# A change to a kernel

A Trainium2 kernel in Tile for eight cores. Each change is traced through the code before it is run; then its result is given, and at the end why.

## The inputs

From the reference program:

~~~python
D_MODEL = 1024
BATCH = 1
SEQ = 2048
DEPTH = 2
GRID_W = 64
CTX_LEN = 256
BRANCH_W = D_MODEL // 4
D_MIX = 4 * BRANCH_W
MLA_V_DIM = 64
MLA_HEADS = BRANCH_W // MLA_V_DIM
MLA_NOPE_DIM = 64
MLA_ROPE_DIM = 32
MLA_QK_DIM = MLA_NOPE_DIM + MLA_ROPE_DIM
MLA_Q_RANK = 192
MLA_KV_RANK = 128
GQA_HEAD_DIM = 64
GQA_HEADS = BRANCH_W // GQA_HEAD_DIM
GQA_KV_HEADS = GQA_HEADS // 2
CHUNK = 128
CM_GROUPS = 4
CM_GDIM = BRANCH_W // CM_GROUPS
FNET_GROUPS = 4
Q_BLOCK = 128
ROPE_THETA = 10000.0
EPS = 1e-6
IN_SPLITS = (
    MLA_Q_RANK, MLA_KV_RANK, MLA_ROPE_DIM, BRANCH_W,
    GQA_HEADS * GQA_HEAD_DIM, GQA_KV_HEADS * GQA_HEAD_DIM, GQA_KV_HEADS * GQA_HEAD_DIM, BRANCH_W,
    BRANCH_W, BRANCH_W, BRANCH_W,
    BRANCH_W, BRANCH_W,
)
IN_WIDTH = sum(IN_SPLITS)
SPLIT_IDX = tuple(sum(IN_SPLITS[: i + 1]) for i in range(len(IN_SPLITS) - 1))
kernel_name = "hybrid_parallel_groups_mla_gqa_gmlp_fnet_dit"
_drawn_inputs = setup_float32
def setup_float32(seed: int = 0) -> dict:
    key = jax.random.key(0)
    ks = jax.random.split(key, 24)
    f32 = jnp.float32
    def nrm(k, shape, scale):
        return jax.random.normal(k, shape, f32) * scale
    def gain(k, shape):
        return 1.0 + 0.02 * jax.random.normal(k, shape, f32)
    L, D = DEPTH, D_MODEL
    return {
        "x": nrm(ks[0], (BATCH, SEQ, D), 1.0),
        "c": nrm(ks[1], (BATCH, D), 1.0),
        "ctx": nrm(ks[2], (BATCH, CTX_LEN, D), 1.0),
        "c_ctx": nrm(ks[3], (D,), 1.0),
        "norm_g": gain(ks[4], (L, D)),
        "w_mod": nrm(ks[5], (L, D, 3 * D), 0.5 * D ** -0.5),
        "b_mod": nrm(ks[6], (L, 3 * D), 0.02),
        "w_in": nrm(ks[7], (L, D, IN_WIDTH), D ** -0.5),
        "mla_q_norm": gain(ks[8], (L, MLA_Q_RANK)),
        "mla_w_uq": nrm(ks[9], (L, MLA_Q_RANK, MLA_HEADS * MLA_QK_DIM), MLA_Q_RANK ** -0.5),
        "mla_kv_norm": gain(ks[10], (L, MLA_KV_RANK)),
        "mla_w_ukv": nrm(ks[11], (L, MLA_KV_RANK, MLA_HEADS * (MLA_NOPE_DIM + MLA_V_DIM)), MLA_KV_RANK ** -0.5),
        "mla_qn": gain(ks[12], (L, MLA_QK_DIM)),
        "mla_kn": gain(ks[13], (L, MLA_QK_DIM)),
        "gqa_qn": gain(ks[14], (L, GQA_HEAD_DIM)),
        "gqa_kn": gain(ks[15], (L, GQA_HEAD_DIM)),
        "cm_ln_g": gain(ks[16], (L, BRANCH_W)),
        "cm_ln_b": nrm(ks[17], (L, BRANCH_W), 0.02),
        "cm_w_s": nrm(ks[18], (L, CM_GROUPS, CHUNK, CHUNK), CHUNK ** -0.5),
        "cm_b_s": gain(ks[19], (L, CM_GROUPS, CHUNK)),
        "fnet_w": nrm(ks[20], (L, BRANCH_W, BRANCH_W), BRANCH_W ** -0.5),
        "w_out": nrm(ks[21], (L, D_MIX, D), D_MIX ** -0.5),
    }
def setup_float32(seed=0):
    import zlib
    import numpy as np
    out = dict(_drawn_inputs(seed))
    spreads = {}
    factors = {'ctx': 8.0,
     'c_ctx': 8.0,
     'norm_g': 7.781,
     'b_mod': 2.866,
     'mla_q_norm': 21.376,
     'mla_w_uq': 5.269,
     'mla_kv_norm': 24.051,
     'mla_qn': 8.0,
     'mla_kn': 8.0,
     'gqa_qn': 8.0,
     'gqa_kn': 8.0,
     'cm_ln_g': 8.0,
     'cm_ln_b': 8.0,
     'cm_b_s': 8.0}
    for name, (base, spread) in spreads.items():
        noise = np.random.default_rng([zlib.crc32(name.encode()), seed]).standard_normal(out[name].shape)
        drawn = base * np.exp(spread * noise) if base else spread * noise
        out[name] = __import__('jax').numpy.asarray(drawn.astype(out[name].dtype))
    for name, factor in factors.items():
        out[name] = (out[name] * factor).astype(out[name].dtype)
    return out
def setup_inputs():
    return {k: jnp.asarray(v).astype(jnp.bfloat16) for k, v in setup_float32(0).items()}
~~~

## The kernel

This version passes the check below. Parts that the changes do not touch are left out, as marked.

~~~python
import contextlib
import numpy as np
import ml_dtypes
import concourse.bass as bass
from concourse import mybir
from concourse.libnrt import PhysicalAddress
from concourse.replica_groups import get_dma_mask_from_physical, logical_to_physical_core_id
BF = mybir.dt.bfloat16
F32 = mybir.dt.float32
HF = mybir.dt.float16
ALU = mybir.AluOpType
ACTF = mybir.ActivationFunctionType
# ... lines 13 to 17 left out
VW = 646
# ... lines 19 to 34 left out
def _consts():
    off, parts = {}, []
    pos = 0
    def add(name, a):
# ... lines 39 to 43 left out
        parts.append(b)
    add("ident", np.eye(128))
# ... lines 46 to 109 left out
def kernel(tc, ins, outs):
    nc = tc.nc
    ins = {k: v[tuple(slice(None) for _ in v.shape)] for k, v in ins.items()}
# ... lines 113 to 130 left out
    ):
# ... lines 132 to 135 left out
        ring = {"m": 0, "free": [0, 1, 2]}
        banks = {}
        def A(shape=(128, 512), dt=F32, hold=False):
            i = ring["free"].pop(0)
            t = ps.tile(list(shape), dt, name="psa", offset=2048 * i)
            if hold:
                banks[id(t)] = i
            else:
                ring["free"].append(i)
            return t
        def rel(t):
            ring["free"].append(banks.pop(id(t)))
# ... lines 148 to 153 left out
        def after(ins_, prev, sync=True):
# ... lines 155 to 199 left out
        def load_w(l, names, W):
            ds_ = []
            for nm in names:
# ... lines 203 to 206 left out
                ds_.append(d_)
            return ds_
        def load_w4(l, W, part):
# ... lines 210 to 212 left out
            for a, b in (((512, 768),), ((0, 512), (768, 1024)))[part]:
                out.append(dma(out=W["w4"][:, :, a:b], in_=ins["w_in"][l, :, 1120 + a : 1120 + b].rearrange("(k p) c -> p k c", p=128)))
# ... lines 215 to 233 left out
        W0, mix = {}, {}
        def C(nm, n, p=128, p_lo=0):
            return cb[p_lo:p, off[nm] : off[nm] + n]
        ident = C("ident", 128)
        ones = C("ones", 128)
        nc.scalar.preload_act_table_set("natural_log_exp_and_others")
        cps = A((128, 1024), BF)
        nc.tensor.transpose(out=cps[:, 0:16], in_=vc0[:, :], identity=C("ident", 16, 16))
# ... lines 242 to 257 left out
        def mod_vec(l):
            mp = A()
# ... lines 260 to 265 left out
        def amod(l):
            for cnd in range(2):
                nc.vector.scalar_tensor_tensor(
                    out=Amod[:, l, cnd, :], in0=modc[l][:, 8:16, cnd], scalar=1.0, in1=vcg[:, 8 * l : 8 * l + 8], op0=ALU.add, op1=ALU.mult
# ... lines 270 to 272 left out
        def mod_rows():
            tp = A()
            nc.tensor.transpose(out=tp[0:6, 0:128], in_=mods[:, 0, :], identity=idf[:])
# ... lines 276 to 281 left out
        def mod_cols():
            tp = A()
            for R in range(8):
                nc.tensor.transpose(out=tp[:, 6 * R : 6 * R + 6], in_=mrows[:, R, :], identity=idf[0:6, 0:6])
# ... lines 286 to 293 left out
        tabm = cst.tile([96, 2, NT], F32, name="tabms")
        dma(out=tabm[:], in_=tm_d[bass.ds(pid, 1), :, :].rearrange("o p (a t) -> (o p) a t", a=2))
        xT = cst.tile([128, 8, NT], F32, name="xT")
        for k2 in range(4):
            tpx = A((128, 2, 512), BF)
            for kk in range(2):
                k = 2 * k2 + kk
                for h in range(2):
                    nc.tensor.transpose(out=tpx[:, kk, h * 128 : h * 128 + 128], in_=xin[:, h, k * 128 : k * 128 + 128], identity=ident)
                nc.tensor.transpose(out=tpx[:, kk, 256:288], in_=cin[:, k * 128 : k * 128 + 128], identity=C("ident", 32, 32))
            if k2 % 2:
                nc.scalar.copy(xT[:, 2 * k2 : 2 * k2 + 2, :], tpx[:, :, 0:NT])
            else:
                nc.vector.tensor_copy(xT[:, 2 * k2 : 2 * k2 + 2, :], tpx[:, :, 0:NT])
        norm = {"ss": PV()}
        banks[id(norm["ss"])] = 7
        for k2 in range(4):
            sq = st.tile([128, 2, NT], BF, name="sq0", tag="sq0", bufs=4)
            xk2 = xT[:, 2 * k2 : 2 * k2 + 2, :]
            if k2 % 2:
                nc.vector.tensor_mul(sq[:], xk2, xk2)
            else:
                nc.scalar.activation(sq[:], xk2, ACTF.Square)
            for kk in range(2):
                nc.tensor.matmul(norm["ss"][:, 0:NT], lhsT=ones, rhs=sq[:, kk, :], start=k2 + kk == 0, stop=k2 + kk == 4)
        cps = A((128, 1024), BF)
        nc.tensor.transpose(out=cps[:, 0:16], in_=vrg[:, :], identity=C("ident", 16, 16))
        nc.vector.tensor_copy(vcg[:], cps[:, 0:16])
        mod_cols()
        amod(0)
        cps = A((128, 1024), BF)
        nc.tensor.transpose(out=cps[:, 0:64], in_=vr[:, :], identity=C("ident", 64, 64))
        nc.vector.tensor_copy(vc_[:], cps[:, 0:64])
        dma(out=wm[:, 1], in_=ins["w_mod"][1].rearrange("(k p) c -> p k c", p=128))
        Kall = cst.tile([128, 8, 6, NT], HF, name="Kall", tag="Kall")
        Call = nc.dram_tensor("Call", [32, 8, VW + 256], BF, kind="Internal")
        load_w(0, ["w2"], W0)
        load_w4(0, W0, 0)
        dma(out=Kall[96:128].rearrange("p r h t -> p (r h t)"), in_=ki_d[:])
        lng = cst.tile([128, 2, 256], BF, name="lng")
        dma(out=lng[:], in_=ins["cm_ln_g"].partition_broadcast(128))
        lnb = cst.tile([128, 2, 256], BF, name="lnb")
        dma(out=lnb[:], in_=ins["cm_ln_b"].partition_broadcast(128))
        p0 = (pid % 4) * 32
        cbz = cst.tile([128, 4, 128], BF, name="cbz")
        nc.gpsimd.memset(cbz[:], 0.0)
        dma(out=cbz[0:2], in_=ins["cm_b_s"].rearrange("l (j g) p -> g (l j) p", g=2))
        cbc = cst.tile([128, 2, 2, 32], BF, name="cbcz")
        nc.gpsimd.memset(cbc[:], 0.0)
        for g in range(2):
            dma(out=cbc[g : g + 1, :, g, :], in_=ins["cm_b_s"][0:1, :, bass.ds(p0, 32)].rearrange("o (j g) p -> o j g p", g=2)[:, :, g, :])
        vnz = cst.tile([128, 2, 4, 128], BF, name="vnz")
        nc.gpsimd.memset(vnz[:], 0.0)
        load_w(0, ["w3", "w5"], W0)
        dfc = cst.tile([128, 2, 64], BF, name="dfcs")
        dma(out=dfc[:], in_=dfc_d[bass.ds(pid, 1), :, :].rearrange("o p (a t) -> (o p) a t", a=2))
        st_es.close()
        wk = es.enter_context(tc.sbuf_pool(name="wk", bufs=2, reuse_waits="tile"))
        cws = wk.tile([128, 8, 128], BF, name="cws", tag="t10", bufs=1)
        dma(out=cws[:], in_=ins["cm_w_s"].rearrange("l g p q -> p (l g) q"))
        cwc = wk.tile([32, 4, 128], BF, name="cwc", tag="att", bufs=1)
        dma(out=cwc[:], in_=ins["cm_w_s"][0, :, bass.ds(p0, 32), :].rearrange("g p q -> p g q"))
        hot_np = np.zeros((8, 128, 2), np.float32)
        for r in range(8):
            hot_np[r, :, r // 4] = 1
# ... lines 359 to 380 stand in the diff
            nc.scalar.activation(sq[:], xT[:, k, :], ACTF.Square)
            norm["sq", k] = sq
        def sumsq_mm(k):
            if k == 0:
                norm["ss"] = A(hold=True)
            nc.tensor.matmul(norm["ss"][:, 0:NT], lhsT=ones, rhs=norm.pop(("sq", k))[:], start=k == 0, stop=k == 7)
        def layer(l, W):
            last = l == 1
            NQ = 256 if last else NT
            def gcol(i, n=128, lo=0):
                return vc_[lo:n, i : i + 1]
            sm = 96.0 ** -0.5
            sg = 64.0 ** -0.5
            gq = cst.tile([128, 2], F32, name=f"gq{l}", tag="gq")
            nc.vector.tensor_scalar_mul(gq[:, 0:1], gcol(38 + l), sm)
            nc.vector.tensor_scalar_mul(gq[:, 1:2], gcol(42 + l), sg)
            rx = wk.tile([128, NT], F32, name="rx", tag="rx", bufs=1)
            nc.scalar.activation(rx[:], norm["ss"][:, 0:NT], ACTF.Ln, bias=EPS, scale=1.0 / 1024)
            nc.scalar.activation(rx[:], rx[:], ACTF.Exp, scale=-0.5)
            rel(norm["ss"])
            ring["free"] = [0, 1, 2]
            hx = wk.tile([128, 8, NT], HF, name="hx", tag="hx", bufs=1)
            def proj(dst, w, c0, M, n=NT):
                for k in range(8):
                    nc.tensor.matmul(dst, lhsT=w[:, k, c0 : c0 + M], rhs=hx[:, k, 0:n], start=k == 0, stop=k == 7)
            pA = A()
            pBC = MM()
            for k in range(8):
                tx = wk.tile([128, NT], F32, name="tx", tag="tx", bufs=3)
                nc.vector.tensor_mul(tx[:], xT[:, k, :], rx[:])
                Ax, sx = Amod[:, l, 0, k : k + 1], modc[l][:, k, 0:1]
                Ac, sc_ = Amod[:, l, 1, k : k + 1], modc[l][:, k, 1:2]
                nc.scalar.activation(hx[:, k, 0:256], tx[:, 0:256], ACTF.Identity, bias=sx, scale=Ax)
                nc.vector.tensor_scalar(hx[:, k, 256:288], tx[:, 256:288], Ac, sc_, op0=ALU.mult, op1=ALU.add)
                for dst, w, c0, M in ((pBC[:, 0:NT], "w0", 128, 128), (pBC[0:96, 512 : 512 + NT], "w0", 256, 96), (pA[:, 0:NT], "w0", 0, 128)):
                    nc.tensor.matmul(dst, lhsT=W[w][:, k, c0 : c0 + M], rhs=hx[:, k, :], start=k == 0, stop=k == 7)
            def hn_s(P, m, n, gain, tabx, s):
                g = dict(P=P, m=m, n=n)
                g["tab"] = tab = wk.tile([P, 2, m, NT], HF, name="tab", tag="pt", bufs=3)
                g["sq"] = wk.tile([P, m, NT], BF, name="sqh", tag="sq", bufs=2)
                nc.scalar.activation(g["sq"][:, :, 0:n], s, ACTF.Square)
                for i in range(2):
                    nc.vector.scalar_tensor_tensor(out=tab[:, i, :, 0:n], in0=s, scalar=gain, in1=tabx[:, i, 0:n].unsqueeze(1).broadcast_to([P, m, n]), op0=ALU.mult, op1=ALU.mult)
                return g
            def hn_n(g):
                P, m, n = g["P"], g["m"], g["n"]
                g["rs"] = wk.tile([P, m, NT], F32, name="rs_", tag="rs_", bufs=2)
                for j in range(m):
                    p = A()
                    nc.tensor.matmul(p[:, 0:n], lhsT=C("ones", 128, P) if P == 96 else C("oblk", 128), rhs=g["sq"][:, j, 0:n], start=True, stop=True)
                    nc.scalar.activation(g["rs"][:, j, 0:n], p[0:P, 0:n], ACTF.Ln, bias=EPS, scale=1.0 / (96 if P == 96 else 64))
                nc.scalar.activation(g["rs"][:, :, 0:n], g["rs"][:, :, 0:n], ACTF.Exp, scale=-0.5)
            def hn_r(g, out):
                P, m, n, tab = g["P"], g["m"], g["n"], g["tab"]
                rot = MM()[0:P, :].rearrange("p (m t) -> p m t", m=2)
                for j in range(m):
                    nc.tensor.matmul(rot[:, j, 0:n], lhsT=C("ident", P, P), rhs=tab[:, 0, j, 0:n], start=True, stop=False)
                    nc.tensor.matmul(rot[:, j, 0:n], lhsT=C("rtm", 96, 96) if P == 96 else C("rtg", 128), rhs=tab[:, 1, j, 0:n], start=False, stop=True)
                out(rot[:, 0:m, 0:n], g["rs"][:, :, 0:n])
            sqkv = wk.tile([128, NT], BF, name="sqkv", tag="sqs")
            nc.scalar.activation(sqkv[64:128], pBC[64:128, 0:NT], ACTF.Square)
            nc.scalar.activation(sqkv[0:64], pBC[0:64, 512 : 512 + NT], ACTF.Square)
            pk2 = MM()
            def k2_half(a):
                for k in range(a, a + 4):
# ... lines 446 to 451 left out
            sskv = A()
# ... lines 453 to 458 left out
            nc.vector.scalar_tensor_tensor(out=ckvn[64:128], in0=pBC[64:128, 0:NT], scalar=gcol(32 + l, 128, 64), in1=rkv[64:128], op0=ALU.mult, op1=ALU.mult)
            nc.vector.scalar_tensor_tensor(out=ckvn[0:64], in0=pBC[0:64, 512 : 512 + NT], scalar=gcol(32 + l, 64), in1=rkv[0:64], op0=ALU.mult, op1=ALU.mult)
            gk2 = hn_s(128, 1, NT, gcol(44 + l), tabg, pk2[:].rearrange("p (m t) -> p m t", m=2)[:, 0:1, 0:NT])
            sqcq = wk.tile([128, 2, NT], BF, name="sqcq", tag="sqcq", bufs=1)
            nc.scalar.copy(cqs[:, 0, 0:NQ], pA[:, 0:NQ])
            def tok_f(ti):
                t0, tn = ((0, 128), (128, 128), (256, 32))[ti]
                pf = A()
# ... lines 467 to 469 left out
                return nc.scalar.copy(dst, pf[0:tn, 0:256])
            v1w = W["ukv"][:].rearrange("p (h c) -> p h c", h=4)[:, :, 64:128]
            def tok_v(ti):
                t0, tn = ((0, 128), (128, 128), (256, 32))[ti]
                p = A()
# ... lines 475 to 478 left out
                return nc.scalar.copy(dst.rearrange("p (h c) -> p h c", c=65)[:, :, 0:64], p[0:tn, 0:384].rearrange("p (h c) -> p h c", c=64))
            mv = wk.tile([128, 3, 2], F32, name="mv", tag="mv", bufs=1)
            rs = wk.tile([128, 3], F32, name="rs", tag="rs", bufs=1)
            def tok_vn(ti):
                t0, tn = ((0, 128), (128, 128), (256, 32))[ti]
                p = A()
# ... lines 485 to 492 left out
                nc.vector.tensor_scalar(z[0:tn, :], p[0:tn, 0:256], mv[0:tn, ti, 0:1], rs[0:tn, ti : ti + 1], op0=ALU.subtract, op1=ALU.mult)
# ... lines 494 to 500 left out
            def k1_s(h0):
                p = MM()
                for j in range(2):
                    h = h0 + j
                    nc.tensor.matmul(p[0:64, j * 512 : j * 512 + NT], lhsT=W["ukv"][:, h * 128 : h * 128 + 64], rhs=ckvn[:], start=True, stop=True)
                    nc.tensor.matmul(p[64:96, j * 512 : j * 512 + NT], lhsT=cb[64:96, off["ident"] + 64 : off["ident"] + 96], rhs=kr[64:96, :], start=True, stop=True)
# ... lines 507 to 531 left out
            def u_step(j):
                p = A(hold=True)
                for k0 in (0, 4):
                    for k in range(k0, k0 + 4):
                        nc.tensor.matmul(p[:, 0:NQ], lhsT=W["w4"][:, k, 256 + 128 * j : 384 + 128 * j], rhs=hx[:, k, 0:NQ], start=k == 0, stop=k == 7)
                    yield
                nc.scalar.copy(uT[:, j, 0:NQ], p[:, 0:NQ])
                rel(p)
            M12 = wk.tile([128, 2, 2, 256], BF, name="M12", tag="t11", bufs=1)
            def m12_step(i):
                p = A(hold=True)
                nc.tensor.matmul(p[:, 0:256], lhsT=C("cc", 128), rhs=W["fw"][:, i, :], start=True, stop=True)
                nc.tensor.matmul(p[:, 256:512], lhsT=C("sc", 128), rhs=W["fw"][:, i, :], start=True, stop=True)
                yield
                nc.scalar.copy(M12[:, i, :, :], p[:].rearrange("p (a c) -> p a c", a=2))
                rel(p)
            def cq_norm():
                sscq = A()
                nc.tensor.matmul(sscq[:, 0:NQ], lhsT=ones, rhs=sqcq[:, 0, 0:NQ], start=True, stop=False)
                nc.tensor.matmul(sscq[:, 0:NQ], lhsT=C("ones", 128, 64), rhs=sqcq[0:64, 1, 0:NQ], start=False, stop=True)
# ... lines 552 to 555 left out
                nc.vector.scalar_tensor_tensor(out=cqn[:, 0, 0:NQ], in0=cqs[:, 0, 0:NQ], scalar=gcol(34 + l), in1=rcq[:, 0:NQ], op0=ALU.mult, op1=ALU.mult)
                nc.vector.scalar_tensor_tensor(out=cqn[0:64, 1, 0:NQ], in0=cqs[0:64, 1, 0:NQ], scalar=gcol(36 + l, 64), in1=rcq[0:64, 0:NQ], op0=ALU.mult, op1=ALU.mult)
# ... lines 558 to 560 left out
            def gate(i):
                wn, c0 = (("w3", 0), ("w4", 0), ("w4", 768), ("w5", 0))[i // 2]
                p = A(hold=True)
                for k0 in (0, 4):
                    for k in range(k0, k0 + 4):
                        nc.tensor.matmul(p[:, 0:NQ], lhsT=W[wn][:, k, c0 + 128 * (i % 2) : c0 + 128 * (i % 2) + 128], rhs=hx[:, k, 0:NQ], start=k == 0, stop=k == 7)
                    yield
                nc.scalar.copy(G[:, i, 0:NQ], p[:, 0:NQ])
                rel(p)
            def gates_act(a):
                nc.scalar.activation(yT[:, a : a + 2, 0:NQ], G[:, a : a + 2, 0:NQ], ACTF.Tanh, scale=0.5)
                nc.gpsimd.tensor_scalar(yT[:, a : a + 2, 0:NQ], yT[:, a : a + 2, 0:NQ], 1.0, 1.0, op0=ALU.add, op1=ALU.mult)
# ... lines 573 to 581 left out
            tok_v(2)
            hn_r(gk2, out_k2)
            nc.scalar.activation(sqcq[:, 0, 0:NQ], cqs[:, 0, 0:NQ], ACTF.Square)
            nc.scalar.activation(sqcq[0:64, 1, 0:NQ], cqs[0:64, 1, 0:NQ], ACTF.Square)
            hn_n(gkb)
            hn_r(gka, out_k1(0))
            hn_r(gkb, out_k1(2))
            cqn = cq_norm()
            if not last:
                tok_f(2)
                tok_vn(2)
            gqa_ = q1_s(0)
            tok_v(0)
            hn_n(gqa_)
            gqb = q1_s(2)
            tok_v(1)
            hn_r(gqa_, out_q1(0))
            tok_f(1)
            if not last:
                tok_f(0)
            if not last:
                mix["V"] = cst.tile([128, 8, 2 * VW], BF, name="Vall", tag="Vall")
            Vall = mix["V"]
            sh_outs = [Kall[0:96].rearrange("p r h t -> p r (h t)"), Vall[:], Call[:]]
            with tc.collective(replica_groups=GRP, shared_outs=[Kall[0:96], Vall[:], Call[:]] + ([] if last else [modl[1][:]]), sems=3 if last else 4) as cc:
                incs = []
                for src, dst, sem in (
                    (xk[:].rearrange("p h t -> p (h t)"), sh_outs[0], cc.sems[0]),
                    (xc[:], sh_outs[2], cc.sems[2]),
                    (xv[:].rearrange("p h t -> p (h t)"), sh_outs[1], cc.sems[1]),
                    *(() if last else ((mods[:, 1, :], modl[1][:], cc.sems[3]),)),
                ):
                    incs.append(cc.remote_dma_broadcast_einops(dst, src, remote_sem=sem, repeat="R p f -> S p R f"))
                for i, (b, acq) in enumerate(((0, Kall[0:96]), (2, Call[:]), (1, Vall[:]), (3, modl[1][:]))[: len(incs)]):
                    cc.wait_inc(cc.sems[b], incs[i], acquire=[acq])
            Kc = wk.tile([128, 6, 256], HF, name="Kc", tag="Kc", bufs=1)
            nc.gpsimd.tensor_copy(Kc[:].rearrange("p h (r t) -> p h r t", r=8), Kall[:, :, :, 256:288].rearrange("p r h t -> p h r t"))
            vcx = wk.tile([128, 2, VW + 256], BF, name="vcx", tag="vcx", bufs=1)
            gq2 = q2_s()
            hn_n(gqb)
            tok_vn(0)
            hn_r(gqb, out_q1(2))
            hn_n(gq2)
            tok_vn(1)
            hn_r(gq2, out_q2)
            nc.scalar.preload_act_table_set("exp_and_others")
            for i in range(4):
                dma(out=vcx[32 * i : 32 * i + 32, :, :], in_=Call[:].rearrange("p (n i) c -> p n i c", i=4)[:, :, i, :])
            if not last:
                load_w4(0, W, 1)
                load_fw(0, W)
            def dfx_load():
                mix["dfx"] = dfx = cst.tile([128, 8, 2, 256], BF, name="dfxs", tag="w1")
                dma(out=dfx[:], in_=df_d[bass.ds(pid, 1), :, :].rearrange("o p (a b t) -> (o p) a b t", a=8, b=2))
            ring["free"] += [3, 4, 5, 6, 7]
            def cm(j):
                wsT = mix["w"][0]
                p = A(hold=True)
                for half in range(2):
                    o = p[:, half * 128 : half * 128 + 128]
                    for g in (2 * j, 2 * j + 1):
                        nc.tensor.matmul(o, lhsT=vnz[:, half, g, :], rhs=wsT[:, l * 4 + g, :], start=g == 2 * j, stop=False)
                    nc.tensor.matmul(o, lhsT=C("sel", 128), rhs=cbz[:, 2 * l + j, :], start=False, stop=True)
                yield
                us = wk.tile([128, NT], BF, name="us", tag="us")
# ... lines 647 to 654 stand in the diff
            def kvh(h):
                return h if h < 4 else 4 + (h - 4) // 2
            def k_pass2(h, kt):
                if kt < 16:
                    R, half = kt // 2, kt % 2
                    return Kall[:, R, kvh(h), half * 128 : half * 128 + 128]
                n = kt - 16
                return Kc[:, kvh(h), n * 128 : n * 128 + 128]
            def qa(h):
                return (qm[:, h, :], 96) if h < 4 else (qg[:, h - 4, :], 64)
            def vh(h, kt):
                o = kvh(h) * 65
                if kt < 16:
                    return vx(kt)[:, o : o + 65]
                return vcx[:, kt - 16, o : o + 65]
            extra = {}
# ... lines 671 to 676 stand in the diff
                h, half = r // 2, r % 2
                q, _ = qa(h)
                if c == 0:
                    mxs[r] = wk.tile([128, 5], F32, name="mx", tag="mx", bufs=2)
                n = 512 if c < 4 else 256
                p = Ss[r, c] = A(hold=True)
                rhs = Kall[:, 2 * c : 2 * c + 2, kvh(h), 0:256] if c < 4 else Kc[:, kvh(h), :]
                nc.tensor.matmul(p[:, 0:n], lhsT=q[:, half * 128 : half * 128 + 128], rhs=rhs, start=True, stop=True)
                nc.vector.tensor_reduce(mxs[r][:, c : c + 1], p[:, 0:n], axis=AX.X, op=ALU.max)
                if c == 4:
                    nms[r] = wk.tile([128, 1], F32, name="nmr", tag="nmr", bufs=3)
                    nc.vector.tensor_reduce(nms[r][:], mxs.pop(r)[:], axis=AX.X, op=ALU.max, negate=True)
            def ex(r, c):
                n = 512 if c < 4 else 256
                if c == 4:
                    Ps[r] = wk.tile([128, 2304], BF, name="P", tag="pt", bufs=3)
                p = Ss.pop((r, c))
                nc.scalar.activation(Ps[r][:, 512 * c : 512 * c + n], p[:, 0:n], ACTF.Exp, bias=nms[r][:])
                rel(p)
                if c == 3:
                    if r % 4 == 2:
                        pt = cst.tile([128, 18, 128], BF, name="PT", tag="w0")
                    elif r in (3, 7):
                        pt = cst.tile([128, 18, 128], BF, name="PT", tag="w1")
                    elif r % 4 == 3:
                        pt = wk.tile([128, 18, 128], BF, name="PT", tag="hx", bufs=1)
                    else:
                        pt = wk.tile([128, 18, 128], BF, name="PT", tag="rs_", bufs=2)
                    pts[r] = pt
                    nc.sync.dma_start_transpose(out=pt[:], in_=Ps.pop(r)[:])
            def pv(r, c, s):
                h, half = r // 2, r % 2
                pt = pts[r]
                if c == 0:
                    pvt[0] = A((128, 65), hold=True)
                o = pvt[0][:]
                for kt in range(4 * c, min(4 * c + 4, 18)):
                    nc.tensor.matmul(o, lhsT=pt[:, kt, :], rhs=vh(h, kt), start=kt == 0, stop=kt == 17)
                if c == 4:
# ... lines 716 to 726 stand in the diff
                    nc.tensor.transpose(out=tpo[:, half * 128 : half * 128 + 128], in_=att[:, half, i * 128 : i * 128 + 128], identity=ident)
                yield
                nc.vector.tensor_mul(yT[:, i, 0:256], tpo[:], G[:, i, 0:256])
                rel(tpo)
            FE = cst.tile([128, 4, 2, 256], BF, name="FE", tag="w2")
            AB = wk.tile([128, 2, 2, 256], BF, name="AB", tag="t10", bufs=1)
            fv = Vall[:].rearrange("p r (h c) -> p r h c", h=2)[:, :, :, 390:646]
            dft = {}
            def fold():
                nc.gpsimd.tensor_add(FE[:], fv[:, 0:4], fv[:, 4:8])
                nc.gpsimd.tensor_sub(fv[:, 4:8], fv[:, 0:4], fv[:, 4:8])
            def dft_step(i):
                if i == 0:
                    dft[0], dft[1] = A(hold=True), A(hold=True)
                ct, par, q = i // 4, (i // 2) % 2, i % 2
                for kt in range(4 * q, 4 * q + 4):
                    src = FE[:, kt // 2, kt % 2, :] if par == 0 else fv[:, 4 + kt // 2, kt % 2, :]
                    nc.tensor.matmul(dft[ct][:, par * 256 : par * 256 + 256], lhsT=src[:, ct * 128 : ct * 128 + 128], rhs=mix["dfx"][:, kt, par, :], start=kt == 0, stop=kt == 7)
            def dft_out():
                for ct in range(2):
                    nc.scalar.copy(AB[:, ct].rearrange("p m (s two) -> p two m s", two=2), dft[ct][:].rearrange("p (two m s) -> p two m s", two=2, m=2))
                    rel(dft[ct])
            def dft_fin(j):
                p = A(hold=True)
                i = 0
                for ct in range(2):
                    for m in range(2):
                        nc.tensor.matmul(p[:, 0:256], lhsT=M12[:, ct, m, j * 128 : j * 128 + 128], rhs=AB[:, ct, m, :], start=i == 0, stop=i == 3)
                        i += 1
                yield
                nc.vector.tensor_mul(yT[:, 6 + j, 0:256], p[:, 0:256], G[:, 6 + j, 0:256])
                rel(p)
            cx = {}
            def ctx_s1(hb):
                p = A(hold=True)
                for i in range(4):
                    h = 4 * hb + i
                    q, P = qa(h)
                    nc.tensor.matmul(p[32 * i : 32 * i + 32, 0:256], lhsT=q[:, 256:288], rhs=Kc[:, kvh(h), :], start=True, stop=True)
                yield
                cx[hb] = wk.tile([128, 1], HF, name="nmc", tag="nm")
                nc.vector.tensor_reduce(cx[hb][:], p[:, 0:256], axis=AX.X, op=ALU.max, negate=True)
                rel(p)
            def ctx_row(hb):
                rowp = A(hold=True)
                P = 96 if hb == 0 else 64
                nc.tensor.matmul(rowp[P : P + 1, 0:128], lhsT=cx[hb][:], rhs=ident, start=True, stop=True)
                yield
                dst = (qm if hb == 0 else qg)[P : P + 1, :, 256:288]
                nc.vector.tensor_copy(dst, rowp[P : P + 1, 0:128].rearrange("p (h t) -> p h t", h=4))
                rel(rowp)
            def ctx_s2():
                p = A(hold=True)
                for h in range(8):
                    q, P = qa(h)
                    for n in range(2):
                        o = (h * 2 + n) * 32
                        nc.tensor.matmul(p[:, o : o + 32], lhsT=k_pass2(h, 16 + n), rhs=q[:, 256:288], start=True, stop=True)
                yield
                cx["pt"] = wk.tile([128, 16, 32], BF, name="ptc", tag="ptc", bufs=1)
                nc.scalar.activation(cx["pt"][:], p[:].rearrange("p (a b) -> p a b", b=32), ACTF.Exp)
                cx["att"] = wk.tile([32, 512], BF, name="attc", tag="attc", bufs=1)
                rel(p)
            def ctx_pv(hb):
                pvc = A(hold=True)
                pvv = pvc[0:32, 0:260].rearrange("p (h c) -> p h c", c=65)
                for i in range(4):
                    h = 4 * hb + i
                    for n in range(2):
                        nc.tensor.matmul(pvv[:, i, :], lhsT=cx["pt"][:, h * 2 + n, :], rhs=vh(h, 16 + n), start=n == 0, stop=n == 1)
                yield
                rec = wk.tile([32, 4, 1], F32, name="recc", tag="recc")
                nc.vector.reciprocal(rec[:], pvv[:, :, 64:65])
                nc.vector.tensor_mul(cx["att"][:, hb * 256 : hb * 256 + 256].rearrange("p (h c) -> p h c", c=64), pvv[:, :, 0:64], rec[:].broadcast_to([32, 4, 64]))
                rel(pvc)
            def ctx_tr():
                tpc = A((128, 4, 32), BF, hold=True)
                for i in range(4):
                    nc.tensor.transpose(out=tpc[:, i, :], in_=cx["att"][:, i * 128 : i * 128 + 128], identity=C("ident", 32, 32))
                yield
                nc.vector.tensor_mul(yT[:, 0:4, 256:288], tpc[:], G[:, 0:4, 256:288])
                rel(tpc)
            def ctx_cm(j):
                p = A(hold=True)
                for n in range(2):
                    nc.tensor.matmul(p[:, 0:64], lhsT=vcx[:, n, VW + j * 128 : VW + 128 + j * 128], rhs=mix["w"][1][:, n, 2 * j : 2 * j + 2, :], start=n == 0, stop=False)
                nc.tensor.matmul(p[:, 0:64], lhsT=C("sel", 128), rhs=cbc[:, j, :, :], start=False, stop=True)
                yield
                us = wk.tile([128, NT], BF, name="us", tag="us")
                for g in range(2):
                    o = slice(64 * g, 64 * g + 64)
                    nc.vector.scalar_tensor_tensor(out=us[o, 0:32], in0=p[o, 32 * g : 32 * g + 32], scalar=0.5, in1=uT[o, j, 256:288], op0=ALU.mult, op1=ALU.mult)
                rel(p)
                nc.gpsimd.tensor_mul(yT[:, 4 + j, 256:288], us[:, 0:32], G[:, 4 + j, 256:288])
            def ctx_f1():
                cx["AB"] = wk.tile([128, 2, 64], BF, name="ABc", tag="ABc", bufs=1)
                p = A(hold=True)
                for ct in range(2):
                    for kt in range(2):
                        nc.tensor.matmul(p[:, ct * 64 : ct * 64 + 64], lhsT=vcx[:, kt, 390 + ct * 128 : 518 + ct * 128], rhs=dfc[:, kt, :], start=kt == 0, stop=kt == 1)
                yield
                nc.vector.tensor_copy(cx["AB"][:].rearrange("p a b -> p (a b)"), p[:, 0:128])
                rel(p)
            def ctx_f2():
                p = A(hold=True)
                for j in range(2):
                    i = 0
                    for ct in range(2):
                        for m in range(2):
                            nc.tensor.matmul(p[:, j * 32 : j * 32 + 32], lhsT=M12[:, ct, m, j * 128 : j * 128 + 128], rhs=cx["AB"][:, ct, m * 32 : m * 32 + 32], start=i == 0, stop=i == 3)
                            i += 1
                yield
                nc.vector.tensor_mul(yT[:, 6:8, 256:288], p[:, 0:64].rearrange("p (a b) -> p a b", a=2), G[:, 6:8, 256:288])
                rel(p)
            wo = cst.tile([128, 8, 1024], BF, name=f"wo_{l}", tag="w4")
            wp = {}
            def wo_load(k):
                dma(out=wo[:, k, :], in_=ins["w_out"][l, 128 * k : 128 * k + 128, :])
            def wo_mm(d, ks):
                if d not in wp:
# ... lines 847 to 870 stand in the diff
            at(93, lambda: dft_fin(0))
            at(94, lambda: dft_fin(1))
            for i in range(3):
# ... lines 874 to 888 stand in the diff
                for fn in extra.get(s, []):
                    g = fn()
                    if g is not None:
                        next(g)
                        tails.append(g)
            for g in tails:
                for _ in g:
                    pass
            wo_mm(3, KS)
            for fn in extra.get(100, []) + extra.get(101, []):
                fn()
            g = fin(3)
            next(g)
            wo_mm(4, KS)
            next(g, None)
            if not last:
                nc.scalar.preload_act_table_set("natural_log_exp_and_others")
                next_weights()
            xo, xtm = None, []
            if last:
                xo = wk.tile([128, 8, 256], BF, name="xo", tag="hx", bufs=1)
            def to_tokens(i):
                t = wk.tile([128, 2, 256], BF, name="xtm", tag="xtm", bufs=4)
                tpo = A((128, 2, 256), BF)
                for h in range(2):
                    for d in range(2):
                        nc.tensor.transpose(out=tpo[:, h, d * 128 : d * 128 + 128], in_=xo[:, 2 * i + d, h * 128 : h * 128 + 128], identity=ident)
                nc.scalar.copy(t[:], tpo[:])
                xtm.append(t)
            for d in range(8):
                wo_mm(d, (3,) if d < 5 else KS + (3,))
                p = wp.pop(d)
                rel(p)
                gtx = modc[l][:, 16 + d, 0:1]
                dst = xo[:, d, :] if last else xT[:, d, 0:256]
                nc.vector.scalar_tensor_tensor(out=dst, in0=p[:, 0:256], scalar=gtx, in1=xT[:, d, 0:256], op0=ALU.mult, op1=ALU.add)
                if not last:
                    nc.vector.scalar_tensor_tensor(out=xT[:, d, 256:288], in0=p[:, 256:288], scalar=modc[l][:, 16 + d, 1:2], in1=xT[:, d, 256:288], op0=ALU.mult, op1=ALU.add)
                    sumsq(d)
                    if d:
                        sumsq_mm(d - 1)
                        if d == 7:
                            sumsq_mm(7)
                elif d % 2 == 0 and d:
                    to_tokens(d // 2 - 1)
                elif d == 7:
                    to_tokens(3)
            return xtm
        W1 = {}
        def next_weights():
            load_w(1, ["w0"], W1)
            load_lat(1, W1)
            load_w(1, ["w1", "w2", "w3", "w5"], W1)
            load_fw(1, W1)
        with tc.manual_schedule(engines={ET.PE, ET.DVE, ET.Activation, ET.SP, ET.Pool}):
            layer(0, W0)
            load_w4(1, W1, 0)
            load_w4(1, W1, 1)
        amod(1)
        with tc.manual_schedule(engines={ET.PE, ET.DVE, ET.Activation, ET.SP, ET.Pool}):
            xtm = layer(1, W1)
        ov = outs[0][0].rearrange("(r h p) d -> p r h d", r=8, h=2)
        oA = cst.tile([128, 3, 8, 512], BF, name="oA", tag="Kall")
        oB = cst.tile([128, 8, 512], BF, name="oB", tag="Vall")
        land = [oA[:, 0], oA[:, 1], oA[:, 2], oB[:]]
# ... lines 954 to 968 left out
~~~

## The check

Each version is built for the chip and then run in the instruction-level simulator with its race detector on. The run must end, and the outputs must be finite and agree with the reference within bounds. A version can fail by a data race, a semaphore race, a deadlock, NaN or inf, wrong values, a read of memory that it has not written, or a refusal by the build. The simulator fills memory that was never written with NaN and refuses most reads of bytes that still belong to an earlier tile. Tile gives a tile its slot at its first write; tiles of one tag take their slots in the order in which the code first writes them, while other ready work may be reordered; a deadlock over slots is found when the kernel is built. The race detector takes semaphore waits and drains, with what follows from them, as order. Queue order serves between TensorE's matmuls and transposes, except in the row-tile case below; on another engine it does not order a compute instruction's write after an earlier compute instruction's read, whatever the distance. It also counts as data races, when nothing orders them, two engines on one PSUM bank and 32-partition quadrant, reads included; two matmuls from different row tiles of one tiling mode into one bank and quadrant; and two Pool instructions in which different Q7 cores both read or both write the same 16 partitions, the cores being counted from each operand's start partition. A wait on an engine's compute instruction covers its earlier compute instructions. Most reads of SBUF or PSUM bytes last written under another tensor's name are refused, padding included.

## Change 1, to the kernel above

~~~diff
--- before.py
+++ after.py
@@ -359,22 +359,27 @@
         hot_d = nc.inline_tensor(hot_np, name="hot")
         hot = cst.tile([128, 2], F32, name="hots")
         dma(out=hot[:], in_=hot_d[bass.ds(pid, 1), :, :].rearrange("o p a -> (o p) a"))
-        def token_mix():
-            wsT = cst.tile([128, 8, 128], BF, name="wsT")
-            for g2 in range(2):
-                tpw = A((128, 4, 128), BF)
+        def token_mix(g2):
+            if g2 == 0:
+                mix["w"] = (cst.tile([128, 8, 128], BF, name="wsT"), cst.tile([128, 2, 4, 32], BF, name="wsTn"))
+            wsT, wsTn = mix["w"]
+            if g2 < 2:
+                tpw = A((128, 4, 128), BF, hold=True)
                 for g in range(4):
                     nc.tensor.transpose(out=tpw[:, g, :], in_=cws[:, g2 * 4 + g, :], identity=ident)
+                yield
                 nc.scalar.copy(wsT[:, g2 * 4 : g2 * 4 + 4, :], tpw[:])
-            wsTc = wk.tile([128, 4, 32], BF, name="wsTc", bufs=1)
-            tpw = A((128, 4, 32), BF)
-            for g in range(4):
-                nc.tensor.transpose(out=tpw[:, g, :], in_=cwc[:, g, :], identity=C("ident", 32, 32))
-            nc.scalar.copy(wsTc[:], tpw[:])
-            wsTn = cst.tile([128, 2, 4, 32], BF, name="wsTn")
-            for n in range(2):
-                nc.gpsimd.tensor_scalar(wsTn[:, n, :, :], wsTc[:], hot[:, n : n + 1], 1.0, op0=ALU.mult, op1=ALU.mult)
-            return wsT, wsTn
+                rel(tpw)
+            else:
+                wsTc = wk.tile([128, 4, 32], BF, name="wsTc", bufs=1)
+                tpw = A((128, 4, 32), BF, hold=True)
+                for g in range(4):
+                    nc.tensor.transpose(out=tpw[:, g, :], in_=cwc[:, g, :], identity=C("ident", 32, 32))
+                yield
+                nc.scalar.copy(wsTc[:], tpw[:])
+                rel(tpw)
+                for n in range(2):
+                    nc.gpsimd.tensor_scalar(wsTn[:, n, :, :], wsTc[:], hot[:, n : n + 1], 1.0, op0=ALU.mult, op1=ALU.mult)
         ET = mybir.EngineType
         def sumsq(k):
             sq = wk.tile([128, NT], BF, name="sqx", tag="sqx", bufs=2)
@@ -647,8 +652,7 @@
                 nc.vector.scalar_tensor_tensor(out=us[:, 0:256], in0=p[:, 0:256], scalar=0.5, in1=uT[:, j, 0:256], op0=ALU.mult, op1=ALU.mult)
                 rel(p)
                 nc.gpsimd.tensor_mul(yT[:, 4 + j, 0:256], us[:, 0:256], G[:, 4 + j, 0:256])
-            def mixw():
-                mix["w"] = token_mix()
+            mixw = token_mix
             def vx(kt):
                 R, half = kt // 2, kt % 2
                 return Vall[:, R, half * VW : half * VW + VW]
@@ -671,6 +675,7 @@
             def at(s, *fns):
                 extra.setdefault(s, []).extend(fns)
             mxs, nms, Ss, Ps, pts = {}, {}, {}, {}, {}
+            tails = []
             pvt = {}
             att = wk.tile([128, 2, 512], BF, name="att", tag="att", bufs=1)
             def smax(r, c):
@@ -716,11 +721,14 @@
                     pts.pop(r)
                     acc = pvt.pop(0)
                     def norm_row():
+                        yield
                         rec = wk.tile([128, 1], F32, name="rec", tag="rec")
                         nc.vector.reciprocal(rec[:], acc[:, 64:65])
                         nc.scalar.activation(att[:, half, h * 64 : h * 64 + 64], acc[:, 0:64], ACTF.Copy, scale=rec[:])
                         rel(acc)
-                    at(s + 2, norm_row)
+                    g = norm_row()
+                    next(g)
+                    tails.append(g)
             def fin(i):
                 tpo = A((128, 256), BF, hold=True)
                 for half in range(2):
@@ -847,24 +855,28 @@
                     wp[d] = A(hold=True)
                 for k in ks:
                     nc.tensor.matmul(wp[d][:, 0:NQ], lhsT=wo[:, k, d * 128 : d * 128 + 128], rhs=yT[:, k, 0:NQ], start=k == 4, stop=k == 3)
-            GS = (1, 4, 8, 11, 14, 17, 22, 27, 32, 37)
+            GS = (0, 3, 8, 10, 13, 18, 23, 28, 33, 38)
             KS = (4, 5, 6, 7, 0, 1, 2)
             at(58, dfx_load)
             for n, f in enumerate((lambda: gate(0), lambda: gate(1), lambda: gate(6), lambda: gate(7), lambda: u_step(0), lambda: gate(4), lambda: u_step(1), lambda: gate(5), lambda: gate(2), lambda: gate(3))):
                 at(GS[n], f)
             for a, n in ((0, 1), (6, 3), (4, 7), (2, 9)):
                 at(GS[n] + 3, lambda a=a: gates_act(a))
-            at(GS[9] + 5, lambda: m12_step(0))
-            at(GS[9] + 8, lambda: m12_step(1))
-            at(GS[7] + 6, lambda: cm(0))
-            at(GS[7] + 10, lambda: cm(1))
+            at(30, lambda: m12_step(0))
+            at(35, lambda: m12_step(1))
+            at(40, lambda: cm(0))
+            at(45, lambda: cm(1))
             at(50, fold)
             for k in range(8):
                 at(5 * (k // 2 + 12) + 4, lambda k=k: wo_load(k))
             if not last:
-                at(13, mixw)
-                for n, f in enumerate((lambda: ctx_s1(0), lambda: ctx_s1(1), lambda: ctx_row(0), lambda: ctx_row(1), ctx_s2, lambda: ctx_pv(0), lambda: ctx_pv(1), ctx_tr, lambda: ctx_cm(0), lambda: ctx_cm(1), ctx_f1, ctx_f2)):
-                    at((35, 38, 40, 44, 48, 50, 54, 58, 60, 65, 68, 70)[n], f)
+                for s_, f in (
+                    (15, lambda: mixw(0)), (20, lambda: mixw(1)), (25, lambda: mixw(2)),
+                    (43, lambda: ctx_s1(0)), (48, lambda: ctx_s1(1)), (50, lambda: ctx_row(0)), (55, lambda: ctx_row(1)),
+                    (58, ctx_s2), (60, lambda: ctx_pv(0)), (63, lambda: ctx_pv(1)), (65, ctx_tr),
+                    (68, lambda: ctx_cm(0)), (70, lambda: ctx_cm(1)), (75, ctx_f1), (78, ctx_f2),
+                ):
+                    at(s_, f)
             for i in range(8):
                 at(85 + i // 2, lambda i=i: dft_step(i))
             at(89, dft_out)
@@ -874,15 +886,14 @@
                 at(96 + i, lambda i=i: wo_mm(i, KS))
             LAG = 4
             for i in range(3):
-                at(5 * (4 * i + 4 + LAG) + 3, lambda i=i: fin(i))
-            tails = []
+                at((53, 73, 83)[i], lambda i=i: fin(i))
             for s in range(80 + 5 * LAG):
                 r, c = s // 5, s % 5
+                tails[:] = [g for g in tails if next(g, tails) is not tails]
                 if 1 <= r < 17:
                     ex(r - 1, (4, 0, 1, 2, 3)[c])
                 if r < 16:
                     smax(r, c)
-                tails = [g for g in tails if next(g, tails) is not tails]
                 if r >= LAG:
                     for cc_ in ((), (0, 1), (2, 3, 4), (), ())[c]:
                         pv(r - LAG, cc_, s)
~~~

### Trace

1. Hunks in order.
   - `token_mix(g2)`: one call becomes a three-part generator. It touches `cws` (tag "t10"), `cwc` (tag "att"), `wsT`, `wsTn`, `wsTc` and one held bank per part.
   - `mixw = token_mix`: an alias that takes an argument.
   - `tails = []` moves up, ahead of `pv`.
   - `norm_row`: becomes a generator put in `tails`. It touches `att` and the accumulator bank.
   - `GS`, `m12_step`, `cm`, the ctx list and `mixw`: new slot numbers.
   - `fin(i)`: slots 53, 73, 83, formerly 43, 63, 83.
   - Main loop: `tails` is advanced at the start of slot s, ahead of `ex` and `smax`.

2. Does the `tails` machinery work? `tails[:] = [...]` changes the list in place, so `pv` appends to the same object. No generator appends while the comprehension runs. In `pv`, `next(g)` stops at the leading `yield`, and the body runs at the start of slot s+1. The names `half`, `h` and `acc` are locals of that call. This holds together.

3. Can the ring run empty, so that `ring["free"].pop(0)` fails? There are 8 banks.
   - `smax` fills five by s=4. From s=5 `ex` releases one before `smax` takes one, so five stay held until row 16.
   - The accumulator is held in slots 5r+1 and 5r+2 from r=4, and released at 5r+3.
   - A gate holds s and s+1; single-yield parts hold only s.
   - Samples: s=13–14 gives 5+1, with `mixw(0)` at 15 after the release. s=21–22 gives 5+1. s=28–29 gives 5+1. s=58 gives 5+1. At 85 the two dft banks come after the last score bank is gone.
   
   The count stays within 8, so the pop is safe.

4. Are the gate results ready? `gate(1)` at 3 copies at 5, `gates_act(0)` at 6. `gate(7)` 10 copies at 12, act at 13. `gate(5)` 28 copies at 30, act at 31. `gate(3)` 38 copies at 40, act at 41. `u_step(1)` finishes at 25, ahead of `cm` at 40. Each producer comes before its reader.

5. Is `fin` late enough? Row 4i+3 finishes `pv` at s=20i+37, and `norm_row` runs at 20i+38: 38, 58, 78. `fin` is at 53, 73, 83, and the last row is normalised at 98, before `fin(3)`. The order holds.

6. Context chain: `ctx_s1` 43 and 48 finish at 44 and 49; `ctx_row` 50 and 55 finish at 51 and 56; `ctx_s2` at 58, `ctx_pv` 60 and 63, `ctx_tr` 65. `ctx_cm` at 68 reads `wsTn`, written at 26. The chain is in order. `mix["w"]` is set at `mixw(0)` in slot 15, before `cm` at 40, and layer 1 reuses it.

7. Which reads of shared tags moved later? `cws` is tag "t10"; its last read is `mixw(1)` at s=20, and the next printed tile of the tag, `AB`, is first written in `dft_out`'s copies from s=89. That is closed by distance in program order. No other tile of `M12`'s tag "t11" is in the printed lines; nothing is concluded there.

8. Another is `cwc = wk.tile([32, 4, 128], BF, name="cwc", tag="att", bufs=1)`. Its reader is `nc.tensor.transpose(out=tpw[:, g, :], in_=cwc[:, g, :], ...)`, now in `mixw(2)` at slot 25; before the change the whole of `token_mix` ran at 13. The tile `att` has the same pool, tag "att" and `bufs=1`. When is `att` first written? Row 0 reaches `pv` at r=LAG=4: slots 21 and 22. The chunk c=4 runs in slot 22, and its `norm_row` now runs at the start of slot 23, formerly 24. Its ScalarE line is `nc.scalar.activation(att[:, half, h * 64 : ...], acc[:, 0:64], ACTF.Copy, ...)`.
   
   So the first write of `att` (slot 23) precedes, in program order, the last read of `cwc` (slot 25). With one slot under the tag, `att` needs `cwc` released, and that release depends on every access to `cwc`, the slot-25 transposes included.

9. Can TensorE reach those transposes while ScalarE stands at that activation? The layer is inside `tc.manual_schedule(engines={ET.PE, ET.DVE, ET.Activation, ...})`, so the code order is taken on each engine, and the Trainium skill's PSUM page states that the ScalarE queue is strict FIFO. Every `ex` from slot 23 on stands behind the blocked activation.
   
   Banks before slot 23's releases: scores (3,2), (3,3), (4,0), (4,1), (4,2) and the accumulator, six held and two free. The ring then appends the accumulator's bank, and after it the bank of (3,2).
   - `smax(4,3)` at 23 takes the first free bank.
   - `u_step(1)` at 23 takes the second.
   - `smax(4,4)` at 24 takes the accumulator's bank. Its last reader is the blocked activation itself.
   
   The matmul of `smax(4,4)` therefore waits on ScalarE. The `cwc` transposes come after it on TensorE, whose matmuls start in program order according to the Trainium skill's TensorE page.

10. The cycle is: `att` write (ScalarE, slot 23) waits for the release of `cwc`; that waits for the transposes (TensorE, slot 25); they stand behind `smax(4,4)` (TensorE, slot 24); it waits for the bank read by the same ScalarE activation. No DMA or other engine breaks it. Even apart from that bank, the next slots' scores need banks that `ex` has still to read, held up in the same queue.

11. Could it show instead as a stale read of `cwc`? The slot is not handed over before the accessors of `cwc` are done, so `att` does not overwrite it; the instructions stall. Nor is it a race, since the wait exists and cannot be met.

12. Remaining operands: the `wsTn` product runs on GpSimd from SBUF `wsTc`, legal; `tpw` tiles are at most 1 KiB, within a bank; the transposes match the old ones. Nothing further turns up.

13. Weighing: the ring, gates, `fin` and context order close. The shared "att" slot forms a cycle in layer 0 on every schedule that keeps the code order, and a slot deadlock is found at build. The forecast is a deadlock.

Verdict before the run: it deadlocks (chance of passing: 4 in 100).

### Result

The version deadlocked.

~~~text
concourse.bass_interp.DeadlockException: Deadlock detected!
Tile att_748 (needed by I-963, InstActivation from kernel.py::727) is waiting for a slot of tag 'att' (without tag= or offset=, a tile's tag is its name) of pool 'wk' (bufs=1); all of that tag's slots are held by cwc_317.
Tile psa_980 (needed by I-981, InstMatmult from kernel.py::689) is waiting for a slot of tag 'offset=0 bytes=2048 bufs=1 align_bytes=32' of pool 'ps' (bufs=1); all of that tag's slots are held by psa_938.
If the tiles on a line above must be live at the same time, raise bufs= for their tag or give some of them another tag.
If tiles on the same bytes must be live at the same time, give one of them other bytes, for example with offset= or a larger ring window.
Core 0, ins I-964, InstActivation from kernel.py::699 deadlocked waiting for instruction I-963, InstActivation from kernel.py::727 to start in instruction I-964
Core 0, ins I-977, InstActivation from kernel.py::699 deadlocked waiting for instruction I-964, InstActivation from kernel.py::699 to start in instruction I-977
Core 0, ins I-979, InstDmaTransposeAnt from kernel.py::711 deadlocked waiting for instruction I-964, InstActivation from kernel.py::699 to complete in instruction I-979
Core 0, ins I-979, InstDmaTransposeAnt from kernel.py::711 deadlocked waiting for instruction I-977, InstActivation from kernel.py::699 to complete in instruction I-979
Core 0, ins I-982, InstTensorReduce from kernel.py::690 deadlocked waiting for instruction I-981, InstMatmult from kernel.py::689 to complete in instruction I-982
Core 0, ins I-984, InstTensorReduce from kernel.py::693 deadlocked waiting for instruction I-982, InstTensorReduce from kernel.py::690 to complete in instruction I-984
Core 0, ins I-985, InstTensorCopy from kernel.py::543 deadlocked waiting for instruction I-977, InstActivation from kernel.py::699 to start in instruction I-985
[cut]
~~~

## Trying a fix

Steps 8 to 10 found it: `att_748` is wanted by I-963 (line 727), `cwc_317` holds the slot, and I-981 (line 689) wants `psa_938`'s bank. Swapping parts 1 and 2 puts the last `cwc` read at slot 20, before `att`'s first write at 23.

~~~diff
--- before.py
+++ after.py
@@ -872,5 +872,5 @@
             if not last:
                 for s_, f in (
-                    (15, lambda: mixw(0)), (20, lambda: mixw(1)), (25, lambda: mixw(2)),
+                    (15, lambda: mixw(0)), (20, lambda: mixw(2)), (25, lambda: mixw(1)),
                     (43, lambda: ctx_s1(0)), (48, lambda: ctx_s1(1)), (50, lambda: ctx_row(0)), (55, lambda: ctx_row(1)),
                     (58, ctx_s2), (60, lambda: ctx_pv(0)), (63, lambda: ctx_pv(1)), (65, ctx_tr),
~~~

The `cwc` transposes on TensorE now precede the `att` write by three slots, so the release can be met. Each part still holds one bank for one slot, so the ring count is unchanged. `mixw(0)` still creates both tiles first. `cws` is last read at 25, far ahead of `AB` at 90, and `wsT` is complete at 26, before `cm` at 40. The remaining risk is a hidden fault, such as the earlier `M12` write against any left-out "t11" tiles. Chance of passing: 86 in 100.

The patched version passed the check.

The pass confirms the order named in the cause; the patched version was not run on a chip. The patch cures the fault: it swaps two parts, adds no wait and keeps three separate parts. It gives up only their numerical order. "`AB` at 90" is wrong: `dft_out` has no `yield`, so its copies run in slot 89. The fear over left-out "t11" tiles was a guess. Giving `cwc` its own tag would be another place, at the cost of space.

## Why change 1 failed

The rule is that a tile takes its slot at its first write, and with `bufs=1` that write waits for every access to the tile before it. Under `manual_schedule` each engine keeps the code order, so none of those accesses may stand behind, or depend on, an instruction that itself waits for the write. Here the `cwc` transposes stood behind the matmul of `smax(4,4)`, whose bank the blocked activation had still to read. Before the change `at(13, mixw)` allowed no such cycle: all reads of `cwc` came in slot 13 and the first write of `att` in slot 24.

On a chip. The build stops while the instructions are being ordered, so no program exists and nothing reaches a chip.

The trace in hindsight. Step 8 decided it, and its slot numbers hold. Step 9's bank count recounts to six held and two free. The result settles step 11: the handover is refused, so no stale read follows. It does not test the order claims of steps 4 to 6; the patched version, which swaps only the slots of `mixw(1)` and `mixw(2)`, passed with the rest of that order. Step 7 left tag "t11" open because no other tile of it is in the printed lines; the patched version passed with `m12_step(0)` still at 30.

To carry over. When work is moved to later slots of a manual schedule, list the tiles it reads that share a one-slot tag, and check that their last reader still comes before the next tile's first write in code order. If it does not, follow its engine's queue and its operands, and make sure that nothing ahead of it waits for that write.
